# A change to a kernel

A Trainium2 kernel in raw Bass. Each change is traced through the code before it is run; then its result is given, and at the end why.

## The inputs

From the reference program:

~~~python
D_MODEL = 1024
BATCH = 1
SEQ = 256
DEPTH = 2
HEAD_DIM = 64
N_HEADS = D_MODEL // HEAD_DIM
H_DSA = N_HEADS // 2
H_FOX = N_HEADS - H_DSA
D_LATENT = D_MODEL // 8
H_IDX = 8
D_IDX = 64
TOPK_MAX = 256
Q_BLOCK = 128
D_FF = ((8 * D_MODEL // 3 + 127) // 128) * 128
N_BUCKETS = 32
MAX_DISTANCE = 128
EPS = 1e-6
NEG = -1e30
kernel_name = 'hybrid_dsa_fox_macaron'
_drawn_inputs = setup_inputs
def setup_inputs(seed: int = 0) -> dict:
    key = jax.random.key(seed)
    ks = jax.random.split(key, 20)
    in_width = H_DSA * HEAD_DIM + D_LATENT + H_IDX * D_IDX + D_IDX + H_IDX + 3 * H_FOX * HEAD_DIM + H_FOX
    f32 = jnp.float32
    def nrm(k, shape, fan_in):
        return jax.random.normal(k, shape, f32) * (fan_in ** -0.5)
    def gain(k, shape):
        return 1.0 + 0.05 * jax.random.normal(k, shape, f32)
    return {
        'x': jax.random.normal(ks[0], (BATCH, SEQ, D_MODEL), f32),
        'ffn1_norm': gain(ks[1], (DEPTH, D_MODEL)),
        'ffn1_gate': nrm(ks[2], (DEPTH, D_MODEL, D_FF), D_MODEL),
        'ffn1_up': nrm(ks[3], (DEPTH, D_MODEL, D_FF), D_MODEL),
        'ffn1_down': nrm(ks[4], (DEPTH, D_FF, D_MODEL), D_FF),
        'mix_norm': gain(ks[5], (DEPTH, D_MODEL)),
        'w_in': nrm(ks[6], (DEPTH, D_MODEL, in_width), D_MODEL),
        'b_forget': 2.0 + 3.0 * jax.random.uniform(ks[7], (DEPTH, H_FOX), f32),
        'ckv_norm': gain(ks[8], (DEPTH, D_LATENT)),
        'w_uk': nrm(ks[9], (DEPTH, D_LATENT, H_DSA, HEAD_DIM), D_LATENT),
        'w_uv': nrm(ks[10], (DEPTH, D_LATENT, H_DSA, HEAD_DIM), D_LATENT),
        'w_out': nrm(ks[11], (DEPTH, D_MODEL, D_MODEL), D_MODEL),
        'ffn2_norm': gain(ks[12], (DEPTH, D_MODEL)),
        'ffn2_gate': nrm(ks[13], (DEPTH, D_MODEL, D_FF), D_MODEL),
        'ffn2_up': nrm(ks[14], (DEPTH, D_MODEL, D_FF), D_MODEL),
        'ffn2_down': nrm(ks[15], (DEPTH, D_FF, D_MODEL), D_FF),
        'rel_bias': 0.5 * jax.random.normal(ks[16], (N_BUCKETS, H_DSA), f32),
        'final_norm': gain(ks[17], (D_MODEL,)),
    }
def setup_inputs(seed=0):
    import zlib
    import numpy as np
    out = dict(_drawn_inputs(seed))
    spreads = {}
    factors = {}
    for name, (base, spread) in spreads.items():
        noise = np.random.default_rng([zlib.crc32(name.encode()), seed]).standard_normal(out[name].shape)
        drawn = base * np.exp(spread * noise) if base else spread * noise
        out[name] = __import__('jax').numpy.asarray(drawn.astype(out[name].dtype))
    for name, factor in factors.items():
        out[name] = (out[name] * factor).astype(out[name].dtype)
    return out
~~~

## The kernel

This version passes the check below. Parts that the changes do not touch are left out, as marked.

~~~python
from contextlib import ExitStack
import numpy as np
import concourse.bass as bass
from concourse import mybir
F32 = mybir.dt.float32
F32R = mybir.dt.float32r
BF16 = mybir.dt.bfloat16
ALU = mybir.AluOpType
ACT = mybir.ActivationFunctionType
P = 128
D = 1024
S = 256
S3 = 3 * P
DEPTH = 2
NB = S // P
KT = D // P
HD = 64
NH = 8
TOPK = S // 4
DFF = ((8 * D // 3 + P - 1) // P) * P
NF = DFF // P
NBUCKET = 32
MAXDIST = 128
EPS = 1e-6
NEG = -1e30
TAKEN = -3e38
LOWEST = -3.4e38
SCALE = HD ** -0.5
W_SCALE = NH ** -0.5
UNIT = 1024
FRONT = 2 * UNIT
CHUNK = 3 * UNIT
MIXC = 12
LC = 2 * NF + MIXC
NCHUNK = DEPTH * LC
TAB = 384
TINY = 8
KW = HD + 2 * NH
MIX_USED = [(KT * (P + KW), TINY), (FRONT, UNIT), (FRONT, UNIT), (FRONT, UNIT), (FRONT, UNIT), (FRONT, UNIT),
            (FRONT, TINY), (FRONT, UNIT), (UNIT, TINY), (FRONT, UNIT), (FRONT, UNIT), (UNIT, UNIT)]
NEXT = [(MIX_USED[0], MIX_USED[1][0]), ((FRONT, UNIT), FRONT)] * (DEPTH - 1) + [(MIX_USED[0], MIX_USED[1][0]), ((0, 0), 0)]
KI, QI, KA, QA, FX = 0, 1, 5, 9, 13
NFEAT = 21
NQI = KA - QI
NWIDE = 8
NTILE = 1 + NFEAT - QA - NWIDE
G_FFN1, G_MIX, G_FFN2, G_CKV, G_BF = 0, KT, 2 * KT, 3 * KT, 3 * KT + 1
NG = G_BF + NH
C_ID = 0
C_GN = C_ID + P
C_CM = C_GN + DEPTH * NG
C_NC = C_CM + S
C_U = C_NC + S3
NC = C_U + NB * S
C_OH = NC
def trunk(nc, x, stream, final_gain, consts, rel_bias, out, table):
    with ExitStack() as ctx:
        def sb(name, shape, dt=F32):
            return ctx.enter_context(nc.sbuf_tensor(name, shape, dt))
        def sems(names):
            return [ctx.enter_context(nc.semaphore(n)) for n in names.split()]
# ... lines 62 to 64 left out
        X = sb("X", [P, NB, D])
# ... lines 66 to 78 left out
        sig = sb("sig", [P, 2, S])
        hg = sb("hg", [P, 2, S])
# ... lines 81 to 88 left out
        val = sb("val", [P, NB, D])
# ... lines 90 to 115 left out
        prT = sb("prT", [P, 2, S3])
# ... lines 117 to 119 left out
        ohi = sb("ohi", [P, KT, S], F32R)
        olo = sb("olo", [P, KT, S], F32R)
        warm = sb("warm", [P, NB])
        spare = sb("spare", [P, 2 * NB])
        ident = cst[:, C_ID:C_ID + P]
        gains_all = cst[:, C_GN:C_CM].rearrange("p (l g) -> p l g", l=DEPTH)
        cmask = cst[:, C_CM:C_CM + S]
        noncausal = cst[:, C_NC:C_NC + S3]
        tri = cst[:, C_U:C_U + NB * S].rearrange("p (b t) -> p b t", b=NB)
        onehot = decay[0:NBUCKET, 0, :]
        rb = decay[0:NBUCKET, 1, 0:NH]
        onehot_r = ohi[0:NBUCKET, 0:2, :].rearrange("p a t -> p (a t)")[:, 0:TAB]
        rbhi, rblo = (olo[0:NBUCKET, 0, i * NH:(i + 1) * NH] for i in range(2))
        tab = prT[0:NH, 0, :]
        ps = ctx.enter_context(nc.psum_tensor("ps", [P, 8, 512], F32))
        GU = 4
        ROWS_FFN, ROWS_MIX = 2, 7
        CB = 2
        KIB = 0
        TABB = 3
        WARMB = 3
        WFB = 3
        SUM = 1
        LOGB, TURNB, PVB, FILLB, VALB = 6, 5, 4, 2, 0
        NPAIR = NH
        TILEB = 5, 4, 3, 2
        tlo = [t[:, i, :] for t in (ur, ht) for i in range(2)]
        tsum = [val[:, i // 2, D // 2 + i % 2 * S:D // 2 + (i % 2 + 1) * S] for i in range(4)]
        front_in, back_in = sems("front_in0 front_in1"), sems("back_in0 back_in1")
        lead_in, x_in = sems("lead_in0 lead_in1 lead_in2"), sems("x_in0 x_in1")
# ... lines 150 to 175 left out
        tr_mm, prT_out, pv_mm = sems("tr_mm prT_out pv_mm")
        rinv_out, prn_out, othi_out, otlo_out = sems("rinv_out prn_out othi_out otlo_out")
        (fin_out,) = sems("fin_out")
        def chunk(l, k, i=0):
            return l * LC + i * 2 + k
        def arrivals(l, k, i=0):
            return (l * (LC // 2) + i + (k // 2 + 1)) * 16
        def front_arrivals(l, k, i=0):
            return arrivals(l, k, i) if k % 2 else (l * (LC // 2) + i + k // 2) * 16
# ... lines 185 to 191 left out
            def load_front(s, i):
                sp.dma_start(raw[:, s, 0:FRONT], stream[bass.ds(i * 2 + s, 1), :, 0:FRONT].rearrange(
                    "a p n -> (a p) n")).then_inc(front_in[s], 16)
            def load_back(s, i):
                sp.dma_start(raw[:, s, FRONT:CHUNK], stream[bass.ds(i * 2 + s, 1), :, FRONT:CHUNK].rearrange(
                    "a p n -> (a p) n")).then_inc(back_in[s], 16)
            def reload(i):
                for s in range(2):
                    sp.wait_ge(w_front, (i * 2 + s - 1) * 2)
                    load_front(s, i)
                    sp.wait_ge(w_back, i * 2 + s - 1)
                    load_back(s, i)
# ... lines 204 to 217 left out
        def _(pool):
# ... lines 219 to 221 left out
            def power(n):
                for b in range(NB):
                    pool.wait_ge(ms_out, n * NB + b + 1)
                    nc.gpsimd.tensor_tensor(rstd[:, b:b + 1], ms[:, b:b + 1], mhalf[:, b:b + 1],
                                            ALU.pow).then_inc(rstd_out, 1)
            def split_front(l, m, half):
                k = NF + m
                s, at = k % 2, slice(half * UNIT, (half + 1) * UNIT)
                pool.wait_ge(w_front, chunk(l, k) * 2 + half)
                pool.wait_ge(hi_front, chunk(l, k) * 2 + (half + 1))
                nc.gpsimd.tensor_tensor(wlo[:, s, at], raw[:, s, at], whi[:, s, at].bitcast(F32),
                                        ALU.subtract).then_inc(w_front, 1)
            def split_back(l, m):
                k = NF + m
                s, at = k % 2, slice(FRONT, CHUNK)
                pool.wait_ge(w_back, chunk(l, k))
                pool.wait_ge(hi_back, chunk(l, k) + 1)
                nc.gpsimd.tensor_tensor(wlo[:, s, at], raw[:, s, at], whi[:, s, at].bitcast(F32),
                                        ALU.subtract).then_inc(w_back, 1)
            def scale(l, t0, t1):
                for t in range(t0, t1):
                    pool.wait_ge(tsum_out, l * NWIDE + (t + 1))
                    nc.gpsimd.tensor_tensor(feat[:, QA + t, :], tsum[t % 4], rows[:, :], ALU.mult).then_inc(scaled_out, 1)
            def share(l, hh):
                n, s = l * 2 * NH + hh + 1, hh % 4
                pool.wait_ge(pr_out, n)
                nc.gpsimd.tensor_tensor(rinv[:, :, hh], rsum[:, :, hh], mone[:, :], ALU.pow).then_inc(rinv_out, 1)
                pool.wait_ge(rinv_out, n)
                for b, at, m in ((0, slice(0, P), P), (1, slice(P, S3), S)):
                    t = nc.gpsimd.tensor_tensor(pr[:, s, at], pr[:, s, at], rinv[:, b, hh:hh + 1].to_broadcast([P, m]),
                                                ALU.mult)
                t.then_inc(prn_out, 1)
# ... lines 254 to 257 left out
            pool.wait_ge(rb_set, 2)
            nc.gpsimd.tensor_tensor(rblo, rb, rbhi.bitcast(F32), ALU.subtract).then_inc(rb_set, 1)
            up = slice(UNIT, FRONT)
            pool.wait_ge(lead_in[2], 16)
# ... lines 262 to 266 left out
            LAST = DEPTH * 3
# ... lines 268 to 297 left out
        def _(act):
            def split_front(l, k, i=0, used=FRONT):
                act.wait_ge(front_in[k % 2], front_arrivals(l, k, i))
                for at in (slice(0, used // 2), slice(used // 2, used)):
                    nc.scalar.copy(whi[:, k % 2, at], raw[:, k % 2, at]).then_inc(hi_front, 1)
            def split_back(l, k, i=0, used=UNIT):
                act.wait_ge(back_in[k % 2], arrivals(l, k, i))
                nc.scalar.copy(whi[:, k % 2, FRONT:FRONT + used],
                               raw[:, k % 2, FRONT:FRONT + used]).then_inc(hi_back, 1)
            def squares(n, b):
                act.wait_ge(x_ready, n * (2 * NB) + (2 * b + 2))
                nc.scalar.activation(xn[:, b, :], X[:, b, :], ACT.Square,
                                     accum_out=ss[:, b:b + 1]).then_inc(ss_out, 1)
            def norm(n, g, l, first=False):
                squares(n, 0)
                if first:
# ... lines 314 to 323 left out
            def ffn(l, phase):
                k0 = phase * (NF + MIXC)
                def step(f, i=0, back=UNIT, front=FRONT):
                    s, n = f % 2, l * (2 * NF) + i * 2 + (phase * NF + f)
                    bank = GU + 2 * s
                    if f > 0:
                        act.wait_ge(gate_mm, n + 1)
                        nc.scalar.copy(glo[:, s, :], ps[:, bank, S:2 * S]).then_inc(glo_out, 1)
                    act.wait_ge(hg_out, n + 1)
                    nc.scalar.activation(sig[:, s, :], hg[:, s, :], ACT.Sigmoid).then_inc(sig_out, 1)
                    if 0 < f < NF - 1:
                        act.wait_ge(front_done, n + 1)
                        nc.scalar.copy(ulo[:, s, :], ps[:, bank + 1, S:2 * S]).then_inc(ulo_out, 1)
                    act.wait_ge(h_out, n + 1)
                    nc.scalar.copy(hhi[:, s, :], hf[:, s, :]).then_inc(hhi_out, 1)
                    if back:
                        if f > 0:
# ... lines 341 to 362 left out
            def mix(l):
                def front(m):
                    split_front(l, NF + m, used=MIX_USED[m][0] if m < MIXC else FRONT)
                def back(m):
                    split_back(l, NF + m, used=MIX_USED[m][1] if m < MIXC else UNIT)
                def probs(hh):
                    act.wait_ge(lg_out, l * 2 * NH + hh + 1)
                    t = hh % 4
                    if hh >= 4:
                        act.wait_ge(tr_mm, l * 2 * NH + hh - 3)
                    nc.scalar.activation(pr[:, t, 0:P], lg[:, t, 0:P], ACT.Exp, bias=nm[:, t, 0:1],
                                         scale=-1.0, accum_out=rsum[:, 0, hh:hh + 1])
                    nc.scalar.activation(pr[:, t, P:S3], lg[:, t, P:S3], ACT.Exp, bias=nm[:, t, 1:2],
                                         scale=-1.0, accum_out=rsum[:, 1, hh:hh + 1]).then_inc(pr_out, 1)
                def out_high(p):
                    act.wait_ge(pv_mm, l * NPAIR + p + 1)
                    nc.scalar.copy(ohi[:, p, :], ps[:, PVB, 0:S]).then_inc(othi_out, 1)
                def query_out(j):
                    act.wait_ge(feat_mm, l * NFEAT + j + 1)
                    nc.scalar.copy(feat[:, j, :], ps[:, GU + j % 2, 0:S]).then_inc(qi_out, 1)
                if l == 0:
                    act.wait_ge(table_out, 32)
                    skew = table[:, P - 1:P - 1 + P * (TAB - 1)].rearrange("h (p y) -> p h y", y=TAB - 1)
                    act.dma_start(bias[:, :, :], skew[:, :, 0:S]).then_inc(bias_in, 16)
                    act.dma_start(fgain[:, :], final_gain).then_inc(fgain_in, 16)
                back(1)
                act.wait_ge(ct_out, l + 1)
                nc.scalar.activation(csq, ct, ACT.Square).then_inc(csq_out, 1)
                query_out(QI)
# ... lines 392 to 410 left out
                def relu_head(h):
                    act.wait_ge(idx_mm, l * NH + h + 1)
                    if h >= 4:
                        act.wait_ge(score_out, l * NH + h - 3)
                    nc.scalar.activation(relu[:, h % 4, :], ps[:, (6, 2)[h // 2 % 2] + h % 2, 0:S3], ACT.Relu,
                                         scale=SCALE * W_SCALE).then_inc(relu_out, 1)
                def key_out(j):
                    act.wait_ge(feat_mm, l * NFEAT + j + 1)
                    nc.scalar.copy(feat[:, j, :], ps[:, GU + j % 2, 0:S]).then_inc(ka_out, 1)
                def tile_low(t):
                    act.wait_ge(feat_mm, l * NFEAT + (QA + t + 1))
                    nc.scalar.copy(tlo[t % 4], ps[:, TILEB[t % 4], S:2 * S]).then_inc(tlo_out, 1)
                relu_head(0)
                relu_head(1)
# ... lines 425 to 436 left out
                for b in range(NB):
                    nc.scalar.copy(val[:, b, 0:D // 2], ps[:, b, :]).then_inc(va_out, 1)
                back(3)
                front(4)
                tile_low(0)
                back(4)
                tile_low(1)
                tile_low(2)
                front(5)
                tile_low(3)
                back(5)
                tile_low(4)
                tile_low(5)
                front(6)
                tile_low(6)
                back(6)
                tile_low(7)
                for p in range(NPAIR + 2):
                    if p >= 2:
                        out_high(p - 2)
                    if p < NPAIR:
                        probs(2 * p)
                        probs(2 * p + 1)
                    if p == 0:
                        act.wait_ge(feat_mm, l * NFEAT + (FX + 5))
                        front(7)
                        act.wait_ge(feat_mm, l * NFEAT + (FX + 6))
                        back(7)
                    if p == 1:
                        act.wait_ge(feat_mm, l * NFEAT + NFEAT)
                        front(8)
                        back(8)
                    if p == 3:
                        act.wait_ge(vf_mm, l * 2 * 4 + 2 * 2)
                        front(9)
                    if p == 4:
                        act.wait_ge(vf_mm, l * 2 * 4 + 2 * 4)
                        for b in range(NB):
                            nc.scalar.mul(val[:, b, D // 2:D], ps[:, VALB + b, :], rstd[:, b:b + 1]).then_inc(vf_out, 1)
                        back(9)
                    if p == 5:
# ... lines 478 to 519 left out
        def _(pe):
            def three(out_, a, b, start, stop):
                nc.tensor.matmul(out_, a[0], b[0], start=start, stop=False)
                nc.tensor.matmul(out_, a[0], b[1], start=False, stop=False)
                return nc.tensor.matmul(out_, a[1], b[0], start=False, stop=stop)
            def wide(bank, a, k):
                nc.tensor.matmul(ps[:, bank, :], a[0], xboth[:, k, :], start=k == 0, stop=False)
                return nc.tensor.matmul(ps[:, bank, 0:S], a[1], xhi[:, k, :], start=False, stop=k == KT - 1)
            def first(pairs, n):
                for k in range(KT):
                    pe.wait_ge(xhi_out, n + k + 1)
                    for out_, a in pairs:
                        nc.tensor.matmul(out_, a(k)[0], xhi[:, k, :], start=k == 0, stop=False)
                        nc.tensor.matmul(out_, a(k)[1], xhi[:, k, :], start=False, stop=False)
                for k in range(KT):
                    pe.wait_ge(xlo_out, n + k + 1)
                    last = [nc.tensor.matmul(out_, a(k)[0], xlo[:, k, :], start=False, stop=k == KT - 1)
                            for out_, a in pairs]
                return last
            def idle(n):
                for _ in range(n):
                    nc.tensor.matmul(ps[:, WARMB, 0:S], chi[:, 0:P], chi[:, :], start=True, stop=True)
            def lead(n):
                def lead_w(part, g, k):
                    return part[:, 0, g * UNIT + k * P:g * UNIT + (k + 1) * P]
                def gate_low(k):
                    nc.tensor.matmul(ps[:, 0, 0:S], lead_w(wlo, 0, k), xhi[:, k, :], start=False, stop=False)
# ... lines 547 to 571 left out
            def relative_bias():
                pe.wait_ge(rb_set, 3)
                nc.tensor.matmul(ps[0:NH, TABB, 0:TAB], rbhi, onehot_r, start=True, stop=False)
                nc.tensor.matmul(ps[0:NH, TABB, 0:TAB], rblo, onehot_r, start=False, stop=True).then_inc(tab_mm, 1)
            def w(s, at, n):
                return whi[:, s, at:at + n], wlo[:, s, at:at + n]
            def xt(k, b=None):
                at = slice(0, S) if b is None else slice(b * P, (b + 1) * P)
                return xhi[:, k, at], xlo[:, k, at]
            def front_here(l, k, i=0, half=1):
                pe.wait_ge(w_front, chunk(l, k, i) * 2 + (half + 1))
            def back_here(l, k, i=0):
                pe.wait_ge(w_back, chunk(l, k, i) + 1)
            def norm(n):
                for b in range(NB):
                    for k in range(KT):
                        if k % 4 == 0:
                            pe.wait_ge(x_ready, n * (2 * NB) + (2 * b + k // 4 + 1))
                        t = nc.tensor.transpose(ps[:, 4 + k // 2, S * (k % 2) + b * P:S * (k % 2) + (b + 1) * P],
                                                X[:, b, k * P:(k + 1) * P], ident)
                        if b == NB - 1 and k % 2 == 1:
                            t.then_inc(xt_mm, 1)
                    if n == 0:
                        idle((8, 2)[b])
            def spread(bank):
                for b in range(NB):
                    t = nc.tensor.matmul(ps[:, bank, b * P:(b + 1) * P], ones[:, :], diag[:, b, :], start=True, stop=True)
                return t
            def spread_rows(n, bank):
                pe.wait_ge(diag_out, n + 1)
                spread(bank).then_inc(rows_mm, 1)
# ... lines 603 to 634 left out
                def down(f, i=0):
                    s, n = f % 2, l * (2 * NF) + i * 2 + (phase * NF + f)
                    back_here(l, k0 + f, i)
                    pe.wait_ge(hlo_out, n + 1)
                    for b in range(NB):
                        h = (hhi[:, s, b * P:(b + 1) * P], hlo[:, s, b * P:(b + 1) * P])
                        for j in range(2):
                            t = three(ps[:, 2 * b + j, :], h, w(s, FRONT + j * 512, 512), f == 0, f == NF - 1)
                            if f == NF - 1 and (b, j) != (1, 1):
                                t.then_inc(acc_mm, 1)
                    t.then_inc(back_done, 1)
# ... lines 646 to 660 left out
            def mix(l):
                def front(m, half=1):
                    front_here(l, NF + m, 0, half)
                    return m % 2
                def back(m):
                    back_here(l, NF + m)
                    return m % 2
                def tile(j, s, at, midway=None, bank=GU):
                    if QI + 2 <= j < QA:
                        pe.wait_ge(qi_out, l * NQI + (j - 2))
                    elif j >= QA + NWIDE + 2:
                        pe.wait_ge(feat_out, l * NTILE + (j - QA - NWIDE))
                    elif j >= QA + NWIDE:
                        pe.wait_ge(tsum_out, l * NWIDE + (j - QA - 1))
                    for k in range(KT):
                        if midway and k == KT // 2:
                            midway()
                        t = three(ps[:, bank + j % 2, 0:S], w(s, at + k * P, P), xt(k), k == 0, k == KT - 1)
                    t.then_inc(feat_mm, 1)
                def wide_tile(t, s, at):
                    if t < 2:
                        pe.wait_ge(ka_out, l * (QA - KA) + (t + 3))
                    elif t < 4:
                        pe.wait_ge(relu_out, l * NH + NH)
                    else:
                        pe.wait_ge(tsum_out, l * NWIDE + (t - 3))
                    for k in range(KT):
                        u = wide(TILEB[t % 4], w(s, at + k * P, P), k)
                    u.then_inc(feat_mm, 1)
                def value(u, b, s, at):
                    for kk in range(2):
                        t = three(ps[:, VALB + b, :], xt(2 * u + kk, b), w(s, at + kk * 512, 512),
                                  2 * u + kk == 0, 2 * u + kk == KT - 1)
                    t.then_inc(vf_mm, 1)
                def project(k, b, s, at):
                    a = ohi[:, k, b * P:(b + 1) * P], olo[:, k, b * P:(b + 1) * P]
                    for j in range(2):
                        t = three(ps[:, 2 * b + j, :], a, w(s, at + j * 512, 512), k == 0, k == KT - 1)
                        if k == KT - 1 and j == 0:
                            t.then_inc(acc_mm, 1)
                    t.then_inc(wo_mm, 1)
                def logits(p):
                    g, h2 = divmod(p, NH // 2)
                    q, key = (QA + h2, KA + h2) if g == 0 else (FX + 2 * h2, FX + 2 * h2 + 1)
                    if p:
                        pe.wait_ge(lg_out, l * 2 * NH + 2 * p)
                    if g and h2 < 2:
                        pe.wait_ge(scaled_out, l * NWIDE + (6 + 2 * h2))
                    elif g:
                        pe.wait_ge(feat_out, l * NTILE + (2 * h2 - 1))
                    for i in range(2):
                        if g == 0:
                            nc.tensor.matmul(ps[:, LOGB + i, 0:S3], nident[:], drop[:], start=True, stop=True)
                    for i in range(2):
                        rows = slice(HD * i, HD * i + HD)
                        nc.tensor.matmul(ps[:, LOGB + i, 0:P], feat[rows, q, 0:P], feat[rows, key, 0:P],
                                         start=g == 1, stop=True, skip_group_check=True)
                    for i in range(2):
                        rows = slice(HD * i, HD * i + HD)
                        nc.tensor.matmul(ps[:, LOGB + i, P:S3], feat[rows, q, P:S], feat[rows, key, :],
                                         start=g == 1, stop=True, skip_group_check=True).then_inc(qk_mm, 1)
                def turn(hh):
                    pe.wait_ge(prn_out, l * 2 * NH + (hh + 1))
                    if hh:
                        pe.wait_ge(prT_out, l * 2 * NH + hh)
                    for j in range(3):
                        t = nc.tensor.transpose(ps[:, TURNB, j * P:(j + 1) * P], pr[:, hh % 4, j * P:(j + 1) * P], ident)
                    t.then_inc(tr_mm, 1)
                def attend(p):
                    pe.wait_ge(prT_out, l * 2 * NH + (2 * p + 2))
                    if p:
                        pe.wait_ge(otlo_out, l * NPAIR + p)
                    if p == NH // 2:
                        pe.wait_ge(vf_out, l * NB + NB)
                    for i in range(2):
                        v = slice((2 * p + i) * HD, (2 * p + i + 1) * HD)
                        nc.tensor.matmul(ps[i * HD:(i + 1) * HD, PVB, 0:S], val[:, 0, v], prT[:, i, 0:S],
                                         start=True, stop=False)
                    for i in range(2):
                        v = slice((2 * p + i) * HD, (2 * p + i + 1) * HD)
                        t = nc.tensor.matmul(ps[i * HD:(i + 1) * HD, PVB, P:S], val[:, 1, v], prT[:, i, S:S3],
                                             start=False, stop=True)
                    t.then_inc(pv_mm, 1)
                def token_major():
                    pe.wait_ge(wft_out, l + 1)
                    for b in range(NB):
                        t = nc.tensor.matmul(ps[:, WFB, b * 2 * NH:(b + 1) * 2 * NH], wft[:, b * P:(b + 1) * P],
                                             ident[0:2 * NH, 0:2 * NH], start=True, stop=True)
                    t.then_inc(wf_mm, 1)
                    pe.wait_ge(csq_out, l + 1)
                    for b in range(NB):
                        t = nc.tensor.matmul(ps[:, CB, b:b + 1], csq[:, b * P:(b + 1) * P], ones[:, 0:1],
                                             start=True, stop=True)
                    t.then_inc(css_mm, 1)
                def latent_rows():
                    pe.wait_ge(cdiag_out, l + 1)
                    spread(CB).then_inc(crows_mm, 1)
# ... lines 758 to 771 left out
                def index(h2, bank):
                    pe.wait_ge(qi_out, l * NQI + (h2 + 1))
                    if h2 >= 2:
                        pe.wait_ge(relu_out, l * NH + 2 * (h2 - 1))
                    for i in range(2):
                        rows = slice(HD * i, HD * i + HD)
                        nc.tensor.matmul(ps[:, bank + i, 0:P], feat[rows, QI + h2, 0:P], feat[rows, KI, 0:P],
                                         start=True, stop=True)
                    for i in range(2):
                        rows = slice(HD * i, HD * i + HD)
                        nc.tensor.matmul(ps[:, bank + i, P:S3], feat[rows, QI + h2, P:S], feat[rows, KI, :],
                                         start=True, stop=True).then_inc(idx_mm, 1)
                pe.wait_ge(feat_out, l * NTILE + 1)
                pe.wait_ge(cn_out, l + 1)
                pe.wait_ge(z_out, l + 1)
                def key(j):
                    if j < KA + 2:
                        pe.wait_ge(qi_out, l * NQI + (j - 2))
                    else:
                        pe.wait_ge(ka_out, l * (QA - KA) + (j - KA - 1))
                    three(ps[:, GU + j % 2, 0:S], w(s, UNIT + (j - KA) * P, P), (chi[:, :], clo[:, :]),
                          True, True).then_inc(feat_mm, 1)
                index(0, 6)
                index(1, 2)
# ... lines 796 to 820 left out
                pe.wait_ge(va_out, l * NB + NB)
                pe.wait_ge(ka_out, (l + 1) * (QA - KA))
                pe.wait_ge(scaled_out, l * NWIDE + (FX - QA))
                logits(0)
                tile(FX + 4, front(5), UNIT, bank=FILLB)
                tile(FX + 5, back(5), FRONT, bank=FILLB)
                logits(1)
                tile(FX + 6, front(6, 0), 0, bank=FILLB)
                turn(0)
                tile(FX + 7, front(6), UNIT, bank=FILLB)
                turn(1)
                logits(2)
                attend(0)
                s = front(7)
                value(0, 0, s, 0)
                value(0, 1, s, 0)
                turn(2)
                value(1, 0, s, UNIT)
                turn(3)
                logits(3)
                attend(1)
                value(1, 1, s, UNIT)
                back(7)
                value(2, 0, s, FRONT)
                turn(4)
                value(2, 1, s, FRONT)
                turn(5)
                logits(4)
                attend(2)
                s = front(8)
                value(3, 0, s, 0)
                turn(6)
                value(3, 1, s, 0)
                turn(7)
                logits(5)
                attend(3)
                s = front(9)
                pe.wait_ge(otlo_out, l * NPAIR + 1)
                pe.wait_ge(vf_out, l * NB + NB)
                project(0, 0, s, 0)
                project(0, 1, s, 0)
                turn(8)
                pe.wait_ge(otlo_out, l * NPAIR + 2)
                project(1, 0, s, UNIT)
                turn(9)
                logits(6)
                attend(4)
                project(1, 1, s, UNIT)
                back(9)
                pe.wait_ge(otlo_out, l * NPAIR + 3)
                project(2, 0, s, FRONT)
                turn(10)
                project(2, 1, s, FRONT)
                turn(11)
                logits(7)
                attend(5)
                s = front(10)
                pe.wait_ge(otlo_out, l * NPAIR + 4)
                project(3, 0, s, 0)
                project(3, 1, s, 0)
                turn(12)
                pe.wait_ge(otlo_out, l * NPAIR + 5)
                project(4, 0, s, UNIT)
                turn(13)
                project(4, 1, s, UNIT)
                attend(6)
                back(10)
                pe.wait_ge(otlo_out, l * NPAIR + 6)
                project(5, 0, s, FRONT)
                turn(14)
                project(5, 1, s, FRONT)
                turn(15)
                s = front(11)
                pe.wait_ge(otlo_out, l * NPAIR + 7)
                project(6, 0, s, 0)
                attend(7)
                project(6, 1, s, 0)
                back(11)
                pe.wait_ge(otlo_out, l * NPAIR + 8)
                project(7, 0, s, FRONT)
                project(7, 1, s, FRONT)
            pe.wait_ge(zero_set, 1)
            idle(19)
            pe.wait_ge(id_in, 16)
            pe.wait_ge(ones_set, 1)
            for l in range(DEPTH):
                norm(l * 3)
                ffn(l, 0)
# ... lines 909 to 913 left out
        def _(dve):
            def split_front(l, k, i=0, used=FRONT, halves=(0, 1)):
                for half in halves:
                    s, at = k % 2, slice(half * (used // 2), (half + 1) * (used // 2))
                    dve.wait_ge(hi_front, chunk(l, k, i) * 2 + (half + 1))
                    nc.vector.tensor_tensor(wlo[:, s, at], raw[:, s, at], whi[:, s, at].bitcast(F32),
                                            ALU.subtract).then_inc(w_front, 1)
            def split_back(l, k, i=0, used=UNIT):
                s, at = k % 2, slice(FRONT, FRONT + used)
                dve.wait_ge(hi_back, chunk(l, k, i) + 1)
                nc.vector.tensor_tensor(wlo[:, s, at], raw[:, s, at], whi[:, s, at].bitcast(F32),
                                        ALU.subtract).then_inc(w_back, 1)
            def wait_apart(sem_, value, column=0):
                dve.wait_ge(sem_, value)
                nc.vector.memset(spare[:, column:column + 1], 0.0)
            def mean(n, b):
                dve.wait_ge(ss_out, n * NB + b + 1)
                nc.vector.tensor_scalar(ms[:, b:b + 1], ss[:, b:b + 1], 1.0 / D, EPS, ALU.mult, ALU.add
                                        ).then_inc(ms_out, 1)
            def norm(n, g, l, k, bank, first=False):
                if first:
                    for i in range(2):
# ... lines 936 to 939 left out
                    nc.vector.tensor_tensor(wlo[:, 0, 0:UNIT], raw[:, 0, 0:UNIT], whi[:, 0, 0:UNIT].bitcast(F32),
                                            ALU.subtract).then_inc(w_front, 1)
                for t in range(KT):
                    if t % 2 == 0:
                        dve.wait_ge(xhi_out, n * KT + (t + 2))
                    nc.vector.scalar_tensor_tensor(
                        out=xlo[:, t, :], in0=ps[:, 4 + t // 2, S * (t % 2):S * (t % 2) + S],
                        scalar=gains_all[:, l, g + t:g + t + 1], in1=xhi[:, t, :].bitcast(F32),
                        op0=ALU.mult, op1=ALU.subtract).then_inc(xlo_out, 1)
                mean(n, 0)
                if first:
# ... lines 951 to 965 left out
            def residual(b, j, factor):
                at = slice(j * 512, (j + 1) * 512)
                nc.vector.scalar_tensor_tensor(out=X[:, b, at], in0=ps[:, 2 * b + j, :], scalar=factor,
                                               in1=X[:, b, at], op0=ALU.mult, op1=ALU.add).then_inc(x_ready, 1)
            def ffn(l, phase):
                k0 = phase * (NF + MIXC)
                def step(f, i=0, back=UNIT, front=FRONT):
                    s, n = f % 2, l * (2 * NF) + i * 2 + (phase * NF + f)
                    dve.wait_ge(gate_mm, n + 1)
                    if f == 0:
                        nc.vector.tensor_tensor(hg[:, s, :], ps[:, 0, 0:S], rows[:, :], ALU.mult).then_inc(hg_out, 1)
                    else:
                        m, bank = l * (2 * NF - 2) + i * 2 + (phase * (NF - 1) + f), GU + 2 * s
                        dve.wait_ge(glo_out, m)
                        nc.vector.tensor_tensor(gsum[:, s, :], ps[:, bank, 0:S], glo[:, s, :], ALU.add).then_inc(gsum_out, 1)
                        dve.wait_ge(gsum_out, m)
                        nc.vector.tensor_tensor(hg[:, s, :], gsum[:, s, :], rows[:, :], ALU.mult).then_inc(hg_out, 1)
                    dve.wait_ge(hg_out, n + 1)
                    nc.vector.tensor_tensor(ur[:, s, :], hg[:, s, :], rows[:, :], ALU.mult).then_inc(ur_out, 1)
                    dve.wait_ge(sig_out, n + 1)
                    dve.wait_ge(ur_out, n + 1)
                    nc.vector.tensor_tensor(ht[:, s, :], ur[:, s, :], sig[:, s, :], ALU.mult).then_inc(ht_out, 1)
                    dve.wait_ge(front_done, n + 1)
                    if f in (0, NF - 1):
# ... lines 990 to 1019 left out
            def mix(l):
                def front(m, halves=(0, 1)):
                    split_front(l, NF + m, used=MIX_USED[m][0] if m < MIXC else FRONT, halves=halves)
                def back(m):
                    split_back(l, NF + m, used=MIX_USED[m][1] if m < MIXC else UNIT)
                def take(r0, r1):
                    ats = slice(0, P), slice(P, S3)
                    for r in range(r0, r1):
# ... lines 1028 to 1034 left out
                        for b in range(NB):
                            wait_apart(top_step, n + (b + 1), NB + b)
                            nc.vector.match_replace(score[:, ats[b]], top8[:, b, :], score[:, ats[b]], TAKEN
                                                    ).then_inc(top_step, 1)
                def maxima(hh):
                    g, h = divmod(hh, NH)
                    s, bank = hh % 4, LOGB + hh % 2
                    if hh == NH:
                        dve.wait_ge(decay_set, 2 * l + 2)
                    wait_apart(qk_mm, l * 2 * NH + (hh + 1), hh % 4)
                    for b, at, n in ((0, slice(0, P), P), (1, slice(P, S3), S)):
                        add = bias[:, h, S - n:S] if g == 0 else decay[:, h, at]
                        t = nc.vector.tensor_tensor_reduce(lg[:, s, at], ps[:, bank, at], add, -SCALE, -LOWEST,
                                                           ALU.add, ALU.min, nm[:, s, b:b + 1])
                    t.then_inc(lg_out, 1)
                def turned(hh):
                    dve.wait_ge(tr_mm, l * 2 * NH + (hh + 1))
                    nc.vector.tensor_copy(prT[:, hh % 2, :], ps[:, TURNB, 0:S3]).then_inc(prT_out, 1)
                def out_low(p):
                    dve.wait_ge(othi_out, l * NPAIR + (p + 1))
                    nc.vector.tensor_tensor(olo[:, p, :], ps[:, PVB, 0:S], ohi[:, p, :].bitcast(F32), ALU.subtract
                                            ).then_inc(otlo_out, 1)
                def tile_out(j, bank=GU):
                    dve.wait_ge(feat_mm, l * NFEAT + j + 1)
                    nc.vector.tensor_tensor(feat[:, j, :], ps[:, bank + j % 2, 0:S], rows[:, :], ALU.mult
                                            ).then_inc(feat_out, 1)
                def tile_sum(t):
                    if t >= 4:
                        dve.wait_ge(scaled_out, l * NWIDE + (t - 3))
                    dve.wait_ge(tlo_out, l * NWIDE + (t + 1))
                    nc.vector.tensor_tensor(tsum[t % 4], ps[:, TILEB[t % 4], 0:S], tlo[t % 4], ALU.add
                                            ).then_inc(tsum_out, 1)
                dve.wait_ge(const_in, 16)
                dve.wait_ge(c_mm, l + 1)
                nc.vector.tensor_tensor(ct, ps[:, CB, 0:S], rows[:, :], ALU.mult).then_inc(ct_out, 1)
                dve.wait_ge(feat_mm, l * NFEAT + KI + 1)
                nc.vector.tensor_copy(wft, ps[HD:KW, KIB, 0:S]).then_inc(wft_out, 1)
                for half in (slice(0, HD), slice(HD, P)):
                    t = nc.vector.tensor_tensor(feat[half, KI, :], ps[0:HD, KIB, 0:S], rows[0:HD, :], ALU.mult)
# ... lines 1074 to 1095 left out
                dve.wait_ge(lz_out, l + 1)
                nc.vector.tensor_tensor(logf[:], mz[:], lz[:], ALU.subtract).then_inc(logf_out, 1)
                front(2, (1,))
                dve.wait_ge(crows_mm, l + 1)
# ... lines 1100 to 1133 left out
                back(5)
                tile_sum(6)
                dve.wait_ge(w_front, chunk(l, NF + 6) * 2)
                front(6, (0,))
                tile_sum(7)
                front(6, (1,))
                back(6)
                dve.wait_ge(bias_in, 16)
                for p in range(NPAIR + 2):
                    if p < NPAIR:
                        maxima(2 * p)
                        maxima(2 * p + 1)
                    if p >= 2:
                        out_low(p - 2)
                    if p == 0:
                        tile_out(FX + 4, FILLB)
                        front(7)
                        tile_out(FX + 5, FILLB)
                    if p == 1:
                        back(7)
                        tile_out(FX + 6, FILLB)
                        turned(0)
                        tile_out(FX + 7, FILLB)
                        turned(1)
                    if p == 2:
                        front(8)
# ... lines 1160 to 1166 left out
                        if p == 4:
                            front(9, (1,))
                        if p == 6:
                            front(10, (1,))
                        turned(2 * p - 1)
                    if p == 5:
                        back(9)
                    if p == 6:
                        back(10)
                    if p == 7:
                        front(11)
                        back(11)
                    if p == 8:
                        front(12)
                back(12)
                dve.wait_ge(acc_mm, l * 8 + 4)
                residual(0, 0, 1.0)
                dve.wait_ge(wo_mm, l * 2 * KT + (2 * KT - 1))
                residual(0, 1, 1.0)
                dve.wait_ge(acc_mm, l * 8 + 5)
                residual(1, 0, 1.0)
                dve.wait_ge(wo_mm, l * 2 * KT + 2 * KT)
                residual(1, 1, 1.0)
            nc.vector.memset(ones[:], 1.0).then_inc(ones_set, 1)
            nc.vector.memset(chi[:].bitcast(F32), 0.0).then_inc(zero_set, 1)
            dve.wait_ge(id_in, 16)
# ... lines 1193 to 1204 left out
            def first_half(b):
                dve.wait_ge(ss_out, n * NB + 2 * b + 1)
                nc.vector.tensor_scalar(part[:, b:b + 1], ssh[:, b, 0:1], 1.0 / D, EPS, ALU.mult, ALU.add
                                        ).then_inc(part_out, 1)
            def whole(b):
                dve.wait_ge(ss_out, n * NB + 2 * b + 2)
                dve.wait_ge(part_out, b + 1)
                nc.vector.scalar_tensor_tensor(out=ms[:, b:b + 1], in0=ssh[:, b, 1:2], scalar=1.0 / D,
                                               in1=part[:, b:b + 1], op0=ALU.mult, op1=ALU.add).then_inc(ms_out, 1)
            def close(b):
                dve.wait_ge(rstd_out, n * NB + b + 1)
                nc.vector.scalar_tensor_tensor(out=xn[:, b, 0:512], in0=X[:, b, 0:512], scalar=rstd[:, b:b + 1],
                                               in1=fgain[:, 0:512], op0=ALU.mult, op1=ALU.mult).then_inc(fin_out, 1)
# ... lines 1218 to 1226 left out
def bucket(dist):
    dist, exact = max(dist, 0), NBUCKET // 2
    if dist < exact:
        return dist
    ratio = MAXDIST // exact
    steps = sum(dist ** exact >= exact ** exact * ratio ** k for k in range(1, exact + 1))
    return min(exact + steps, NBUCKET - 1)
def shape_constants():
    c = np.zeros((P, NC + TAB), np.float32)
    row, col = np.arange(P)[:, None], np.arange(P)[None, :]
    c[:, C_ID:C_ID + P] = row == col
    c[:, C_CM + P:C_CM + S] = np.where(col > row, np.float32(NEG), np.float32(0))
    c[:, C_NC:C_NC + P] = c[:, C_NC + 2 * P:C_NC + S3] = col > row
    for b in range(NB):
        c[:, C_U + b * S:C_U + (b + 1) * S] = b * P + row <= np.arange(S)[None, :]
    for y in range(TAB):
        c[bucket(2 * P - 1 - y), C_OH + y] = 1
    return c
def by_k(w, n):
    layers, k, cols = w.shape
    return w.reshape(layers, k // P, P, cols // n, n).transpose(0, 3, 2, 1, 4).reshape(layers, cols // n, P, -1)
# ... lines 1248 to 1250 left out
    for name, at in (("ffn1", 0), ("ffn2", NF + MIXC)):
# ... lines 1252 to 1256 left out
    at = np.cumsum([0, hw, P, NH * HD, HD, NH, hw, hw, hw, NH])
# ... lines 1258 to 1293 left out
def kernel(**inputs):
    import concourse.bacc as bacc
    from concourse.bass_utils import run_bass_kernel_spmd
    arrays = lay_out({k: np.asarray(v) for k, v in inputs.items()})
    nc = bacc.Bacc("TRN2", target_bir_lowering=False, num_devices=1)
    args = [nc.dram_tensor(k, v.shape, F32, kind="ExternalInput").ap() for k, v in arrays.items()]
    out = nc.dram_tensor("out", (NB, P, D), F32, kind="ExternalOutput").ap()
    table = nc.dram_tensor("table", (NH, P * TAB), F32, kind="Internal").ap()
    trunk(nc, *args, out, table)
    r = run_bass_kernel_spmd(nc, [arrays], core_ids=[0])
    return r.results[0]["out"].reshape(1, S, D)
~~~

## The check

Each version is built for the chip and then run in the instruction-level simulator with its race detector on. The run must end, and the outputs must be finite and agree with the reference within bounds. A version can fail by a data race, a semaphore race, a deadlock, NaN or inf, wrong values, a read of memory that it has not written, or a refusal by the build. The simulator fills memory that was never written with NaN and refuses most reads of bytes that still belong to an earlier tile.

## Change 1, to the kernel above

~~~diff
--- before.py
+++ after.py
@@ -131,6 +131,7 @@
         onehot_r = ohi[0:NBUCKET, 0:2, :].rearrange("p a t -> p (a t)")[:, 0:TAB]
         rbhi, rblo = (olo[0:NBUCKET, 0, i * NH:(i + 1) * NH] for i in range(2))
         tab = prT[0:NH, 0, :]
+        turned_at = [prT[:, i, :] for i in range(2)] + [t[:, :, :].rearrange("p a t -> p (a t)")[:, 0:S3] for t in (sig, hg)]
         ps = ctx.enter_context(nc.psum_tensor("ps", [P, 8, 512], F32))
         GU = 4
         ROWS_FFN, ROWS_MIX = 2, 7
@@ -375,8 +376,8 @@
                     nc.scalar.activation(pr[:, t, P:S3], lg[:, t, P:S3], ACT.Exp, bias=nm[:, t, 1:2],
                                          scale=-1.0, accum_out=rsum[:, 1, hh:hh + 1]).then_inc(pr_out, 1)
                 def out_high(p):
-                    act.wait_ge(pv_mm, l * NPAIR + p + 1)
-                    nc.scalar.copy(ohi[:, p, :], ps[:, PVB, 0:S]).then_inc(othi_out, 1)
+                    act.wait_ge(pv_mm, l * NPAIR + p + 2)
+                    nc.scalar.copy(ohi[:, p:p + 2, :].rearrange("p a t -> p (a t)"), ps[:, PVB, :]).then_inc(othi_out, 2)
                 def query_out(j):
                     act.wait_ge(feat_mm, l * NFEAT + j + 1)
                     nc.scalar.copy(feat[:, j, :], ps[:, GU + j % 2, 0:S]).then_inc(qi_out, 1)
@@ -452,11 +453,11 @@
                 back(6)
                 tile_low(7)
                 for p in range(NPAIR + 2):
-                    if p >= 2:
-                        out_high(p - 2)
                     if p < NPAIR:
                         probs(2 * p)
                         probs(2 * p + 1)
+                    if p % 2 and p > 1:
+                        out_high(p - 3)
                     if p == 0:
                         act.wait_ge(feat_mm, l * NFEAT + (FX + 5))
                         front(7)
@@ -728,18 +729,19 @@
                     t.then_inc(tr_mm, 1)
                 def attend(p):
                     pe.wait_ge(prT_out, l * 2 * NH + (2 * p + 2))
-                    if p:
+                    if p and p % 2 == 0:
                         pe.wait_ge(otlo_out, l * NPAIR + p)
                     if p == NH // 2:
                         pe.wait_ge(vf_out, l * NB + NB)
+                    at = p % 2 * S
                     for i in range(2):
                         v = slice((2 * p + i) * HD, (2 * p + i + 1) * HD)
-                        nc.tensor.matmul(ps[i * HD:(i + 1) * HD, PVB, 0:S], val[:, 0, v], prT[:, i, 0:S],
-                                         start=True, stop=False)
+                        nc.tensor.matmul(ps[i * HD:(i + 1) * HD, PVB, at:at + S], val[:, 0, v],
+                                         turned_at[p % 2 * 2 + i][:, 0:S], start=True, stop=False)
                     for i in range(2):
                         v = slice((2 * p + i) * HD, (2 * p + i + 1) * HD)
-                        t = nc.tensor.matmul(ps[i * HD:(i + 1) * HD, PVB, P:S], val[:, 1, v], prT[:, i, S:S3],
-                                             start=False, stop=True)
+                        t = nc.tensor.matmul(ps[i * HD:(i + 1) * HD, PVB, at + P:at + S], val[:, 1, v],
+                                             turned_at[p % 2 * 2 + i][:, S:S3], start=False, stop=True)
                     t.then_inc(pv_mm, 1)
                 def token_major():
                     pe.wait_ge(wft_out, l + 1)
@@ -830,7 +832,6 @@
                 tile(FX + 7, front(6), UNIT, bank=FILLB)
                 turn(1)
                 logits(2)
-                attend(0)
                 s = front(7)
                 value(0, 0, s, 0)
                 value(0, 1, s, 0)
@@ -838,6 +839,7 @@
                 value(1, 0, s, UNIT)
                 turn(3)
                 logits(3)
+                attend(0)
                 attend(1)
                 value(1, 1, s, UNIT)
                 back(7)
@@ -846,13 +848,13 @@
                 value(2, 1, s, FRONT)
                 turn(5)
                 logits(4)
-                attend(2)
                 s = front(8)
                 value(3, 0, s, 0)
                 turn(6)
                 value(3, 1, s, 0)
                 turn(7)
                 logits(5)
+                attend(2)
                 attend(3)
                 s = front(9)
                 pe.wait_ge(otlo_out, l * NPAIR + 1)
@@ -864,7 +866,6 @@
                 project(1, 0, s, UNIT)
                 turn(9)
                 logits(6)
-                attend(4)
                 project(1, 1, s, UNIT)
                 back(9)
                 pe.wait_ge(otlo_out, l * NPAIR + 3)
@@ -873,27 +874,28 @@
                 project(2, 1, s, FRONT)
                 turn(11)
                 logits(7)
+                attend(4)
                 attend(5)
                 s = front(10)
                 pe.wait_ge(otlo_out, l * NPAIR + 4)
                 project(3, 0, s, 0)
+                turn(12)
                 project(3, 1, s, 0)
-                turn(12)
+                turn(13)
                 pe.wait_ge(otlo_out, l * NPAIR + 5)
                 project(4, 0, s, UNIT)
-                turn(13)
+                turn(14)
                 project(4, 1, s, UNIT)
-                attend(6)
+                turn(15)
                 back(10)
                 pe.wait_ge(otlo_out, l * NPAIR + 6)
                 project(5, 0, s, FRONT)
-                turn(14)
+                attend(6)
+                attend(7)
                 project(5, 1, s, FRONT)
-                turn(15)
                 s = front(11)
                 pe.wait_ge(otlo_out, l * NPAIR + 7)
                 project(6, 0, s, 0)
-                attend(7)
                 project(6, 1, s, 0)
                 back(11)
                 pe.wait_ge(otlo_out, l * NPAIR + 8)
@@ -1049,11 +1051,11 @@
                     t.then_inc(lg_out, 1)
                 def turned(hh):
                     dve.wait_ge(tr_mm, l * 2 * NH + (hh + 1))
-                    nc.vector.tensor_copy(prT[:, hh % 2, :], ps[:, TURNB, 0:S3]).then_inc(prT_out, 1)
+                    nc.vector.tensor_copy(turned_at[hh % 4], ps[:, TURNB, 0:S3]).then_inc(prT_out, 1)
                 def out_low(p):
-                    dve.wait_ge(othi_out, l * NPAIR + (p + 1))
-                    nc.vector.tensor_tensor(olo[:, p, :], ps[:, PVB, 0:S], ohi[:, p, :].bitcast(F32), ALU.subtract
-                                            ).then_inc(otlo_out, 1)
+                    dve.wait_ge(othi_out, l * NPAIR + (p + 2))
+                    high, low = (t[:, p:p + 2, :].rearrange("p a t -> p (a t)") for t in (ohi, olo))
+                    nc.vector.tensor_tensor(low, ps[:, PVB, :], high.bitcast(F32), ALU.subtract).then_inc(otlo_out, 2)
                 def tile_out(j, bank=GU):
                     dve.wait_ge(feat_mm, l * NFEAT + j + 1)
                     nc.vector.tensor_tensor(feat[:, j, :], ps[:, bank + j % 2, 0:S], rows[:, :], ALU.mult
@@ -1143,8 +1145,8 @@
                     if p < NPAIR:
                         maxima(2 * p)
                         maxima(2 * p + 1)
-                    if p >= 2:
-                        out_low(p - 2)
+                    if p % 2 and 1 < p < NPAIR:
+                        out_low(p - 3)
                     if p == 0:
                         tile_out(FX + 4, FILLB)
                         front(7)
@@ -1176,8 +1178,8 @@
                     if p == 7:
                         front(11)
                         back(11)
-                    if p == 8:
-                        front(12)
+                out_low(NPAIR - 2)
+                front(12)
                 back(12)
                 dve.wait_ge(acc_mm, l * 8 + 4)
                 residual(0, 0, 1.0)
~~~

### Trace

1. Hunks in order.
 - `turned_at`: four [P, 384] F32 targets: `prT[:,0]`, `prT[:,1]`, first 384 columns of `sig`, first 384 of `hg`.
 - ACT `out_high(p)`: waits `pv_mm` p+2, copies all of bank 4 into `ohi[:, p:p+2]`, `othi_out` +2. In the loop it follows `probs` and runs at p = 3, 5, 7, 9 as `out_high(0,2,4,6)`.
 - PE `attend(p)`: columns `p % 2 * S` onward of bank 4, operands `turned_at[p % 2 * 2 + i]`; only even p waits on `otlo_out`.
 - PE order: attends issued in pairs; turns 12 to 15 moved earlier.
 - DVE `turned`: slot hh % 4. `out_low(p)`: pair-wide, `otlo_out` +2, at p = 3, 5, 7 and once after the loop. `front(12)` moves behind `out_low(6)`.

2. Shapes. `sig` and `hg` are [P, 2, 256]; flattened they hold 512 columns, cut to 384. `TURNB[:, 0:S3]` is 384. `ohi[:, p:p+2, :]` flattens to 512, equal to `ps[:, PVB, :]` (512 fp32, one 2 KiB bank). The DVE subtraction has one PSUM input and one SBUF input. The same rearrange already serves `onehot_r`. No tensor is added, so space is unchanged.

3. Do the attends read what was turned? hh=0,1 go to slots 0,1, and `attend(0)` reads indices 0,1. hh=2,3 go to 2,3, and `attend(1)` reads 1*2+i = 2,3. hh=12,13 go to 0,1 for `attend(6)`; hh=14,15 to 2,3 for `attend(7)`. `prT_out` waits 2p+2 are 2, 4, 14, 16. They match.

4. Can `turned(4)` overwrite slot 0 while `attend(0)` reads it? `turned(4)` waits `tr_mm` 5, from `turn(4)`. PE order is logits(3), attend(0), attend(1), value(1,1), value(2,0), turn(4). The Trainium skill on TensorE says matmuls complete in program order, so `tr_mm` 5 follows the reads. Likewise turn(8) follows attend(2),(3), and turn(12) follows attend(4),(5). The last trip has no later turn in the layer; `turned(0)` of the next layer follows much later PE work.

5. `sig` and `hg` around the FFN. ACT writes `sig`, and DVE waits `sig_out` and reads it for `ht` before mix; DVE itself then writes `turned(2)`. ACT's read of `hg` is covered by the same `sig_out`. After mix, DVE writes `hg` only behind `gate_mm`, later on PE than `attend(7)`; ACT writes `sig` behind `hg_out`. Ordered both ways. Whether a left-out line views these buffers for something alive in mix cannot be told; the printed aliases `tlo` and `tsum` use `ur`, `ht` and `val`.

6. Bits in bank 4. `attend(1)` has `start=True` on columns 256:512, which clears bits over the bank in its quadrants. Does that damage `attend(0)`? Its accumulation into 128:256 is finished, and only bits are cleared, not data. Within attend(1), i=0 and i=1 occupy different quadrants (partitions 0-63, 64-127), and the second matmul adds at 384:512 where its own start matmul set the bits. Sums are right.

7. Collisions in bank 4. `attend(2)` waits `otlo_out` 2, reached only by `out_low(0)`, which waited `othi_out` 2 from `out_high(0)`. `attend(3)` follows attend(2) on PE, with no reader until `pv_mm` 4. `out_high(0)` waits `pv_mm` 2, so both halves are written. For `attend(0)`, the earlier user of bank 4 is wide tile 5, read by `tile_low(5)` and `tile_sum(5)`; `prT_out` 2 comes after `tile_sum(7)` on strict-FIFO DVE. After mix, the next norm's transposes into bank 4 wait `x_ready`, from residuals behind `out_low(6)`.

8. Increments of 2. `othi_out` and `otlo_out` go 0, 2, 4, 6, 8 per layer, and 8 = NPAIR, so layer 1 bases hold. PE waits for 1, 3, 5, 7 are met at 2, 4, 6, 8, when both slices exist. Each semaphore has one incrementing instruction family in order. The Trainium skill's overview says compute semaphores increment by 1; it does not say that the build refuses 2. This leaves some risk.

9. Deadlock, first pair. DVE p=2 does maxima 4,5 and (by the visible `turned(2 * p - 1)`) turned 3; its partner is partly left out. Then p=3: maxima 6,7 need logits(3), after turn(3), which needs turned(2). `out_low(0)` needs ACT `out_high(0)`, after probs 6,7 (lg_out 8, given), and `pv_mm` 2. attend(1) needs `prT_out` 4, from p=2. No cycle.

10. Middle. DVE p=5: maxima 10,11 need logits(5), after turn(7), which needs turned(6), p=4. `out_low(2)` needs `pv_mm` 4; attend(3) needs turned(7), p=4, and attend(2) needs `otlo_out` 2, p=3. turn(10) waits behind `otlo_out` 3, met at p=5, and back(9), also p=5. ACT `front(9)` waits `vf_mm` 4: value(1,1) follows attend(1) as before. attend(4) needs `vf_out`, ACT p=4, and `otlo_out` 4, p=5. Clean.

11. Tail. DVE p=7: maxima 14,15; `out_low(4)` needs attend(5), which needs turned(11), p=6. PE then does project(3,0), turn(12), project(3,1), turn(13), wait `otlo_out` 5 (now 6), project(4,0), turn(14) (needs turned(13), p=7), project(4,1), turn(15) (needs turned(14), p=8). DVE's front(11), back(11) stand between; their buffers are freed by project(1) and project(2), before turn(12). ACT's waits for those are left out. attend(6) needs `otlo_out` 6, given; attend(7) needs turned(15). `out_high(6)` at p=9, then `out_low(6)`, release project(6) at wait 7. Buffer needs of chunk 12 are project(4) and (5), neither of which waits for `out_low(6)`.

12. Moved turns and other buffers. turn(12) at its new spot still waits `prn_out` 13 and `prT_out` 12, so bank 5 is free. `lg` slots: logits(2) still follows turn(1), and logits(7) follows turn(11), so probs of four heads earlier are done. `pr` reuse keeps its `tr_mm` wait. `out_low(6)` before `front(12)` keeps the order of `w_front` increments, all later ones of the layer following on DVE.

13. Weighing. No printed access lacks an order and no wait closes a loop. The riskiest new access is `turned(hh)` writing `sig`/`hg` and reusing slot hh % 4; it is closed by `dve.wait_ge(tr_mm, ...)` behind the in-order attends, and by `sig_out` before mix. Left over are unseen views of `sig`/`hg` and the +2 increments. The forecast is a pass.

Verdict before the run: it passes the check (chance of passing: 86 in 100).

### Result

The version passed the check. It also gave the right result on a Trainium2 chip.

## Why change 1 passed

A near version failed with a data race:

~~~text
PsumBankConflict: PSUM bank conflict (core 0): DVE READ(ps) and the earlier Activation READ(ps) both use PSUM bank 4, partitions 0-31, and nothing orders them: the earlier instruction is Activation instruction #256 and engine DVE is only synchronized with Activation instructions through #255.
Prior Instruction I-701 : ACT TensorCopy wait:S[pv_mm]>=2 out=[dt.float32r@ohi_set+256:[[2048, 128], [1, 256]]] in=[dt.float32@ps_set+2304:[[4096, 128], [1, 256]]]  update:S[othi_out]++1
[cut]
~~~

From that version to this one:

~~~diff
--- before.py
+++ after.py
@@ -377,6 +377,6 @@
                                          scale=-1.0, accum_out=rsum[:, 1, hh:hh + 1]).then_inc(pr_out, 1)
                 def out_high(p):
-                    act.wait_ge(pv_mm, l * NPAIR + p // 2 * 2 + 2)
-                    nc.scalar.copy(ohi[:, p, :], ps[:, PVB, p % 2 * S:p % 2 * S + S]).then_inc(othi_out, 1)
+                    act.wait_ge(pv_mm, l * NPAIR + p + 2)
+                    nc.scalar.copy(ohi[:, p:p + 2, :].rearrange("p a t -> p (a t)"), ps[:, PVB, :]).then_inc(othi_out, 2)
                 def query_out(j):
                     act.wait_ge(feat_mm, l * NFEAT + j + 1)
@@ -459,5 +459,4 @@
                     if p % 2 and p > 1:
                         out_high(p - 3)
-                        out_high(p - 2)
                     if p == 0:
                         act.wait_ge(feat_mm, l * NFEAT + (FX + 5))
@@ -1055,7 +1054,7 @@
                     nc.vector.tensor_copy(turned_at[hh % 4], ps[:, TURNB, 0:S3]).then_inc(prT_out, 1)
                 def out_low(p):
-                    dve.wait_ge(othi_out, l * NPAIR + (p + 1))
-                    nc.vector.tensor_tensor(olo[:, p, :], ps[:, PVB, p % 2 * S:p % 2 * S + S], ohi[:, p, :].bitcast(F32), ALU.subtract
-                                            ).then_inc(otlo_out, 1)
+                    dve.wait_ge(othi_out, l * NPAIR + (p + 2))
+                    high, low = (t[:, p:p + 2, :].rearrange("p a t -> p (a t)") for t in (ohi, olo))
+                    nc.vector.tensor_tensor(low, ps[:, PVB, :], high.bitcast(F32), ALU.subtract).then_inc(otlo_out, 2)
                 def tile_out(j, bank=GU):
                     dve.wait_ge(feat_mm, l * NFEAT + j + 1)
@@ -1149,5 +1148,4 @@
                     if p % 2 and 1 < p < NPAIR:
                         out_low(p - 3)
-                        out_low(p - 2)
                     if p == 0:
                         tile_out(FX + 4, FILLB)
@@ -1182,5 +1180,4 @@
                         back(11)
                 out_low(NPAIR - 2)
-                out_low(NPAIR - 1)
                 front(12)
                 back(12)
~~~

The easiest place to break was the evacuation of bank 4, which now holds two pairs and is read by ACT for `ohi` and by DVE for `olo`. Here ACT reads the bank once, in `nc.scalar.copy(ohi[:, p:p + 2, :]...)`, and only that completed copy raises `othi_out` by 2. DVE's `dve.wait_ge(othi_out, l * NPAIR + (p + 2))` therefore admits its read after ACT's only read of the pair. The next pair cannot open early: `attend(2)` waits for `otlo_out` 2, and `out_high(2)` waits for `pv_mm` 4.

The near version issued two ACT copies, one per half, each adding 1. `out_low(0)` waited for `othi_out` 1, which the first copy meets while the second may still be reading. The message fits: I-701 waits `pv_mm` 2, reads `ps_set+2304` (256 columns into bank 4) and writes `ohi_set+256`, so it is `out_high(1)`. DVE was synchronized only through #255, the copy before it. The DVE reader is not named; it is likely `out_low(0)`.

The deciding rule is that two engines may not touch one bank and quadrant unordered, even read against read and in different columns. The message applies it, and the Trainium skill's PSUM page states it as a measured hardware error. A chip run of the near version is not shown.

The trace in hindsight. The forecast was right. Step 7 decided it: it has `out_low(0)` waiting for `othi_out` 2 from `out_high(0)`, and `attend(2)` waiting for `otlo_out` 2. It never set ACT's read against DVE's read as a bank conflict, and step 13 called the `sig`/`hg` slot reuse the riskiest access, whereas the near version broke at the shared bank 4. The result settles the +2 increments of step 8, which build and run, and shows no conflict from unseen views of `sig` and `hg` (step 5). Step 9 on `turned(2)`, step 11 on ACT's part of the tail and step 12 on the `w_front` order rested partly on left-out lines.

To carry over. When two results are packed into one PSUM bank that two engines evacuate, check that the second engine's wait covers every read of that bank by the first engine, the other half's read included, and not only the half it needs as data.
